# A change to a kernel

A Trainium2 kernel in Tile for eight cores. Each change is traced through the code before it is run; then its result is given, and at the end why.

## The inputs

From the reference program:

~~~python
D_MODEL = 1024
BATCH = 1
SEQ = 512
DEPTH = 2
N_META = 16
N_A_LAYERS = DEPTH // 2
N_B_LAYERS = DEPTH - N_A_LAYERS
POOL_WINDOWS = (2, 4, 8, 16)
POOL_GROUP = D_MODEL // len(POOL_WINDOWS)
SB_HEADS = 16
SB_HEAD_DIM = D_MODEL // SB_HEADS
Q_BLOCK = 128
PEER_HEADS = 8
PEER_N_KEYS = 128
PEER_N_EXPERTS = PEER_N_KEYS * PEER_N_KEYS
PEER_TOPK = 16
PEER_QUERY_DIM = 256
PEER_HALF = PEER_QUERY_DIM // 2
PEER_CHUNK = 16
EPS = 1e-6
kernel_name = "yoco_pool_stickbreak_peer"
_drawn_inputs = setup_float32
def setup_float32(seed: int = 0) -> dict:
    key = jax.random.key(0)
    ks = jax.random.split(key, 16)
    f = jnp.float32
    D = D_MODEL
    nrm = lambda k, shape, s: jax.random.normal(k, shape, f) * s
    return {
        "x": jax.random.normal(ks[0], (BATCH, SEQ, D), f),
        "meta_tokens": nrm(ks[1], (N_META, D), 1.0),
        "norm_mix": 1.0 + nrm(ks[2], (DEPTH, D), 0.02),
        "norm_ffn": 1.0 + nrm(ks[3], (DEPTH, D), 0.02),
        "pool_w": nrm(ks[4], (N_A_LAYERS, len(POOL_WINDOWS), POOL_GROUP, POOL_GROUP), POOL_GROUP ** -0.5),
        "pool_scale": 0.5 + nrm(ks[5], (N_A_LAYERS, D), 0.05),
        "kv_norm": 1.0 + nrm(ks[6], (D,), 0.02),
        "w_kv": nrm(ks[7], (D, 2 * D), D ** -0.5),
        "k_norm": 1.0 + nrm(ks[8], (SB_HEAD_DIM,), 0.02),
        "w_q": nrm(ks[9], (N_B_LAYERS, D, D), D ** -0.5),
        "q_norm": 1.0 + nrm(ks[10], (N_B_LAYERS, SB_HEAD_DIM), 0.02),
        "w_o": nrm(ks[11], (N_B_LAYERS, D, D), D ** -0.5),
        "peer_wq": nrm(ks[12], (DEPTH, D, PEER_HEADS * PEER_QUERY_DIM), D ** -0.5),
        "peer_keys": nrm(ks[13], (DEPTH, PEER_HEADS, 2, PEER_N_KEYS, PEER_HALF), PEER_HALF ** -0.5),
        "peer_u": nrm(ks[14], (DEPTH, PEER_N_EXPERTS, D), D ** -0.5),
        "peer_v": nrm(ks[15], (DEPTH, PEER_N_EXPERTS, D), 0.25),
    }
def setup_float32(seed=0):
    import zlib
    import numpy as np
    out = dict(_drawn_inputs(seed))
    spreads = {}
    factors = {'norm_mix': 2.785, 'kv_norm': 3.449, 'k_norm': 6.424, 'q_norm': 6.15}
    for name, (base, spread) in spreads.items():
        noise = np.random.default_rng([zlib.crc32(name.encode()), seed]).standard_normal(out[name].shape)
        drawn = base * np.exp(spread * noise) if base else spread * noise
        out[name] = __import__('jax').numpy.asarray(drawn.astype(out[name].dtype))
    for name, factor in factors.items():
        out[name] = (out[name] * factor).astype(out[name].dtype)
    return out
def setup_inputs():
    return {k: jnp.asarray(v).astype(jnp.bfloat16) for k, v in setup_float32(0).items()}
~~~

## The kernel

This version passes the check below.

~~~python
import numpy as np
import ml_dtypes
import concourse.bass as bass
from concourse import mybir
BF = mybir.dt.bfloat16
F32 = mybir.dt.float32
U32 = mybir.dt.uint32
AF = mybir.ActivationFunctionType
OP = mybir.AluOpType
AX = mybir.AxisListType
GROUPS = [list(range(8))]
NEG = -30000.0
EPS = 1e-6
WINDOWS = (2, 4, 8, 16)
ROWN = [16, 8, 5, 4, 3, 2, 2, 2]
NCAND = 50
TIE = 1e-4
def input_shard_spec():
    core = ("core_a", "core_b", "hbm")
    return {
        "peer_u": (None, core, None),
        "peer_v": (None, core, None),
        "w_q": (None, None, core),
    }
def _band_tables():
    band = np.zeros((8, 96, 4, 66), np.float32)
    rc = np.zeros((8, 66, 4), np.float32)
    for r in range(8):
        rows = {}
        for k in range(16):
            if r > 0:
                rows[16 + 64 * r - 16 + k] = k
            rows[k] = 80 + k
        for k in range(64):
            rows[16 + 64 * r + k] = 16 + k
        for c in range(66):
            pos = 16 + 64 * r + c if c < 64 else 2 * r + (c - 64)
            for g, w in enumerate(WINDOWS):
                cnt = min(pos + 1, w)
                for p in range(pos - cnt + 1, pos + 1):
                    band[r, rows[p], g, c] += 1.0
                band[r, rows[pos], g, c] -= cnt
                rc[r, c, g] = 1.0 / cnt
    return band, rc
def kernel(tc, ins, outs):
    from contextlib import ExitStack
    with ExitStack() as es:
        _body(tc, ins, outs, es)
def _body(tc, ins, outs, es):
    nc = tc.nc
    bf = ml_dtypes.bfloat16
    out = outs[0]
    pid = nc.sync.partition_id()
    consts = es.enter_context(tc.sbuf_pool(name="consts", bufs=1))
    big = es.enter_context(tc.sbuf_pool(name="big", bufs=1))
    wk = es.enter_context(tc.sbuf_pool(name="wk", bufs=1))
    st = es.enter_context(tc.sbuf_pool(name="st", bufs=2))
    un = es.enter_context(tc.sbuf_pool(name="un", bufs=3))
    ch = es.enter_context(tc.sbuf_pool(name="ch", bufs=2))
    dr = es.enter_context(tc.tile_pool(name="dr", bufs=2, space=bass.MemoryType.DRAM))
    mm = es.enter_context(tc.psum_pool(name="mm", bufs=2))
    ps = es.enter_context(tc.psum_pool(name="ps", bufs=4))
    ident = np.eye(128, dtype=np.float32)
    cb = np.zeros((128, 128 * 5), np.float32)
    cb[:, 0:128] = ident
    cb[:, 128:256] = np.arange(128)[None, :]
    cb[:, 256:384] = np.where(np.arange(128)[None, :] < np.arange(128)[:, None], 0.0, NEG)
    for a in range(2):
        cb[64 * a:64 * a + 64, 384 + 64 * a:384 + 64 * a + 64] = 1.0 / 64
    for k in range(128):
        u_, h_ = (k % 64) // 16, k % 8
        cb[k, 512 + u_ * 32 + h_ * 4:512 + u_ * 32 + h_ * 4 + 4] = 1.0
    qs_np = np.zeros((128, 17 + 8), np.float32)
    qm_np = np.zeros((16, 17 + 32), np.float32)
    for t in range(64):
        for hg in range(2):
            qs_np[hg * 64 + t, t // 4] = 1.0
            qs_np[hg * 64 + t, 17 + (t % 4) * 2 + hg] = 1.0
    for t in range(2):
        for hd in range(8):
            qm_np[t * 8 + hd, 16] = 1.0
            qm_np[t * 8 + hd, 17 + t * 8 + hd] = 1.0
    band_np, rc_np = _band_tables()
    cb_d = nc.inline_tensor(cb.astype(bf), name="c_bf")
    qs_d = nc.inline_tensor(qs_np, name="c_qs")
    qm_d = nc.inline_tensor(qm_np, name="c_qm")
    band_d = nc.inline_tensor(band_np.reshape(8, 96, 264).astype(bf), name="c_band")
    rc_d = nc.inline_tensor(rc_np.reshape(8, 264), name="c_rc")
    x = ins["x"]
    meta = ins["meta_tokens"]
    xin = wk.tile([96, 1024], BF, name="xin", tag="S1")
    hal = ((pid + 7) % 8) * 64 + 48
    nc.sync.dma_start(out=xin[16:80, :], in_=x[0, bass.ds(pid * 64, 64), :])
    nc.sync.dma_start(out=xin[0:16, :], in_=x[0, bass.ds(hal, 16), :])
    nc.scalar.dma_start(out=xin[80:96, :], in_=meta[:, :])
    xown = wk.tile([66, 1024], BF, name="xown", tag="act")
    nc.sync.dma_start(out=xown[0:64, :], in_=x[0, bass.ds(pid * 64, 64), :])
    nc.sync.dma_start(out=xown[64:66, :], in_=meta[bass.ds(pid * 2, 2), :])
    cbt = consts.tile([128, 640], BF, name="cbt")
    nc.scalar.dma_start(out=cbt[:], in_=cb_d[:, :])
    identb = cbt[:, 0:128]
    iota = cbt[:, 128:256]
    maskneg = cbt[:, 256:384]
    blk64 = cbt[:, 384:512]
    sel = cbt[:, 512:640]
    qs = consts.tile([128, 25], F32, name="qs")
    nc.gpsimd.dma_start(out=qs[:], in_=qs_d[:, :])
    qm = consts.tile([16, 49], F32, name="qm")
    nc.gpsimd.dma_start(out=qm[:], in_=qm_d[:, :])
    qsb = consts.tile([128, 17], BF, name="qsb")
    qmb = consts.tile([16, 17], BF, name="qmb")
    nc.gpsimd.tensor_copy(out=qsb[:], in_=qs[:, 0:17])
    nc.gpsimd.tensor_copy(out=qmb[:], in_=qm[:, 0:17])
    band = consts.tile([96, 4, 66], BF, name="band")
    nc.sync.dma_start(out=band[:], in_=band_d[bass.ds(pid, 1), :, :].rearrange("o p (g t) -> (o p) g t", g=4))
    rc = consts.tile([66, 4], F32, name="rc")
    nc.sync.dma_start(out=rc[:], in_=rc_d[bass.ds(pid, 1), :].rearrange("o (t g) -> (o t) g", g=4))
    mhalf = consts.tile([128, 1], F32, name="mhalf")
    nc.vector.memset(mhalf[:], -0.5)
    def bcast(ap1024, rows, name, tag):
        t = consts.tile([rows, 1024], BF, name=name, tag=tag)
        nc.gpsimd.dma_start(out=t[:], in_=ap1024.broadcast_to([rows, 1024]))
        return t
    g_mix0 = bcast(ins["norm_mix"][0:1, :], 96, "g_mix0", "gA")
    pw = wk.tile([128, 4, 2, 256], BF, name="pw", tag="split")
    nc.gpsimd.dma_start(out=pw[:], in_=ins["pool_w"][0].rearrange("g (k p) d -> p g k d", p=128))
    psc = wk.tile([66, 1024], BF, name="psc", tag="S2")
    nc.gpsimd.dma_start(out=psc[:], in_=ins["pool_scale"][0:1, :].broadcast_to([66, 1024]))
    g_ffn0 = bcast(ins["norm_ffn"][0:1, :], 66, "g_ffn0", "gC")
    def load_wq(layer, after=None, lazy=False):
        t = big.tile([128, 8, 2048], BF, name="wq", tag="wq")
        if after is not None:
            nc.gpsimd.tensor_copy(out=t[:, 0, 0:2048:512], in_=after[:, 0:4, 0, 0])
        src = ins["peer_wq"][layer].rearrange("(q d) n -> q d n", d=8)
        kt = wk.tile([128, 16, 128], BF, name="knat", tag="qT")
        nc.sync.dma_start(out=kt[:], in_=ins["peer_keys"][layer].rearrange("h p (m r) c -> (h p m) r c", r=16))
        def part(k):
            nc.sync.dma_start(out=t[:, :, 512 * k:512 * k + 512], in_=src[:, :, 512 * k:512 * k + 512])
        if lazy:
            return t, kt, part
        for k in range(4):
            part(k)
        return t, kt
    def load_v(layer, after=None):
        t = big.tile([128, 16, 1024], BF, name="vw")
        if after is not None:
            nc.gpsimd.tensor_copy(out=t[0:1, 0:16:4, 0:1], in_=after)
        src = ins["peer_v"][layer].rearrange("(i p) d -> p i d", p=128)
        for k in range(0, 16, 4):
            nc.sync.dma_start(out=t[:, k:k + 4, :], in_=src[:, k:k + 4, :])
        return t
    def load_u(layer, lazy=False):
        ut = big.tile([128, 4, 2048, 2], BF, name="ut", tag="ut")
        ut32 = ut[:].rearrange("q b e p -> q b (e p)").bitcast(F32)
        src = ins["peer_u"][layer].rearrange("(e r) (a f) -> a r e f", r=32, a=4)
        blocks = {}
        def part(k):
            t = blocks[k] = un.tile([128, 8, 256], BF, name="unat", tag="unat")
            for a in range(4):
                nc.sync.dma_start(out=t[32 * a:32 * a + 32, :, :], in_=src[a, :, 8 * k:8 * k + 8, :])
        def flip(k):
            t32 = blocks[k][:].rearrange("q e f -> q (e f)").bitcast(F32).rearrange("q (e c b) -> q e b c", e=8, b=4)
            o32 = ut32[:, :, 256 * k:256 * k + 256].rearrange("q b (e r) -> q e b r", e=8)
            for b in range(4):
                nc.vector.transpose(out=o32[:, :, b, :], in_=t32[:, :, b, :])
        if lazy:
            return ut, part, flip
        for k in range(8):
            part(k)
            flip(k)
        return ut
    def transpose_k(kt):
        t = wk.tile([128, 16, 128], BF, name="keysT", tag="keysT")
        tv = t[:].rearrange("c h n -> c (h n)").rearrange("c (q r) -> c r q", r=16)
        for b in range(2):
            p = ps.tile([128, 8, 128], BF, name="ps")
            for k in range(8):
                nc.tensor.transpose(p[:, k, :], kt[:, b * 8 + k, :], identb)
            nc.any.tensor_copy(out=tv[:, b * 8:(b + 1) * 8, :], in_=p[:])
        return t
    def rstd_of(src, rows, junk):
        ss = st.tile([rows, 1], F32, name="ss")
        nc.scalar.activation(junk[:], src, AF.Square, accum_out=ss[:])
        nc.vector.tensor_scalar(ss[:], ss[:], 1.0 / 1024, EPS, OP.mult, OP.add)
        r = st.tile([rows, 1], F32, name="rs")
        nc.gpsimd.tensor_tensor(out=r[:], in0=ss[:], in1=mhalf[0:rows, :], op=OP.pow)
        return r
    def rstd_sum(T, n=2):
        ss = st.tile([T, 1], F32, name="ss")
        nc.vector.reduce_sum(out=ss[:], in_=ssq[0:T, 0:n], axis=AX.X)
        nc.vector.tensor_scalar(ss[:], ss[:], 1.0 / 1024, EPS, OP.mult, OP.add)
        r = st.tile([T, 1], F32, name="rs")
        nc.gpsimd.tensor_tensor(out=r[:], in0=ss[:], in1=mhalf[0:T, :], op=OP.pow)
        return r
    def to_T(hn, T):
        p = ps.tile([128, 8, 128], BF, name="ps")
        for d in range(8):
            nc.tensor.transpose(p[:, d, 0:T], hn[:, d * 128:(d + 1) * 128], identb[0:T, 0:T])
        t = wk.tile([128, 8, T], BF, name="hnT", tag="hnT")
        nc.vector.tensor_copy(out=t[:], in_=p[:, :, 0:T])
        return t
    def allgather(dst, src, pattern="R p k t -> S p R k t"):
        with tc.collective(replica_groups=GROUPS, shared_outs=[dst], sems=1) as cc:
            (recv,) = cc.sems
            inc = cc.remote_dma_broadcast_einops(dst, src, remote_sem=recv, repeat=pattern)
            cc.wait_inc(recv, inc, acquire=[dst])
    def alltoall(dst, src, pattern="R p S f -> S p R f"):
        with tc.collective(replica_groups=GROUPS, shared_outs=[dst], sems=1) as cc:
            (recv,) = cc.sems
            inc = cc.remote_dma_broadcast_einops(dst, src, remote_sem=recv, rearrange=pattern)
            cc.wait_inc(recv, inc, acquire=[dst])
    u0, upart, flip = load_u(0, lazy=True)
    wq0, kn0, wpart = load_wq(0, lazy=True)
    for k in range(4):
        wpart(k)
    for k in range(3):
        upart(k)
    hn0 = wk.tile([96, 1024], BF, name="hn0", tag="hn")
    r0 = rstd_of(xin[:], 96, hn0)
    hf0 = wk.tile([96, 1024], F32, name="hf0", tag="qf")
    scratch = big.tile([96, 2, 1024], BF, name="vw")
    hl0 = scratch[:, 0]
    pooled = wk.tile([128, 2, 8, 66], BF, name="pooled", tag="hnT2")
    h = wk.tile([66, 1024], F32, name="h")
    ssq = wk.tile([66, 4], F32, name="ssq")
    hnj = wk.tile([66, 1024], BF, name="hnj", tag="rr")
    with tc.manual_schedule(engines={mybir.EngineType.PE, mybir.EngineType.DVE, mybir.EngineType.Activation}):
        pb, pm = {}, {}
        for s in range(7):
            if s < 4:
                g = s
                sl = slice(g * 256, g * 256 + 256)
                nc.vector.scalar_tensor_tensor(out=hf0[:, sl], in0=xin[:, sl], scalar=r0[:], in1=g_mix0[:, sl],
                                               op0=OP.mult, op1=OP.mult)
                nc.scalar.copy(hn0[:, sl], hf0[:, sl])
            if 1 <= s < 5:
                g = s - 1
                sl = slice(g * 256, g * 256 + 256)
                nc.vector.tensor_tensor(out=hl0[:, sl], in0=hf0[:, sl], in1=hn0[:, sl], op=OP.subtract)
                pb[g] = ps.tile([128, 2, 66], F32, name="ps")
                for k in range(2):
                    c0 = g * 256 + k * 128
                    nc.tensor.matmul(pb[g][:, k, :], lhsT=hn0[:, c0:c0 + 128], rhs=band[:, g, :], start=True, stop=False)
                    nc.tensor.matmul(pb[g][:, k, :], lhsT=hl0[:, c0:c0 + 128], rhs=band[:, g, :], start=False, stop=True)
                nc.scalar.copy(pooled[:, 0, 2 * g:2 * g + 2, :], pb[g][:])
            if 2 <= s < 6:
                g = s - 2
                nc.vector.tensor_tensor(out=pooled[:, 1, 2 * g:2 * g + 2, :], in0=pb[g][:],
                                        in1=pooled[:, 0, 2 * g:2 * g + 2, :], op=OP.subtract)
                pm[g] = ps.tile([66, 256], F32, name="ps")
                for k in range(4):
                    nc.tensor.matmul(pm[g][:], lhsT=pooled[:, k // 2, 2 * g + k % 2, :], rhs=pw[:, g, k % 2, :],
                                     start=(k == 0), stop=(k == 3))
            if s >= 3:
                g = s - 3
                sl = slice(g * 256, g * 256 + 256)
                tmp = st.tile([66, 256], F32, name="mixs")
                nc.vector.scalar_tensor_tensor(out=tmp[:], in0=pm[g][:], scalar=rc[:, g:g + 1], in1=psc[:, sl],
                                               op0=OP.mult, op1=OP.mult)
                eng = nc.gpsimd if g < 3 else nc.vector
                eng.tensor_tensor(out=h[:, sl], in0=tmp[:], in1=xown[:, sl], op=OP.add)
                nc.scalar.activation(hnj[:, sl], h[:, sl], AF.Square, accum_out=ssq[:, g:g + 1])
    early = transpose_k(kn0)
    todo = list(range(8))
    def turn(layer, n=1):
        for _ in range(n):
            if layer == 0 and todo:
                k = todo.pop(0)
                flip(k)
                if k + 3 < 8:
                    upart(k + 3)
    def fold_load():
        gl = consts.tile([18, 128], BF, name="gl")
        nc.sync.dma_start(out=gl[0:8, :], in_=ins["norm_mix"][1].rearrange("(k p) -> k p", p=128))
        nc.sync.dma_start(out=gl[8:16, :], in_=ins["kv_norm"].rearrange("(k p) -> k p", p=128))
        for a in range(2):
            nc.sync.dma_start(out=gl[16:17, a * 64:a * 64 + 64], in_=ins["q_norm"][0:1, :])
            nc.sync.dma_start(out=gl[17:18, a * 64:a * 64 + 64], in_=ins["k_norm"][:].unsqueeze(0))
        wqk = wk.tile([128, 2, 8, 128], BF, name="wqk", tag="keysT")
        wva = wk.tile([128, 8, 128], BF, name="wva", tag="hnT2")
        wqa = [wqk[:, 0], wqk[:, 1], wva[:]]
        wkv = ins["w_kv"].rearrange("(k p) c -> p k c", p=128)
        nc.sync.dma_start(out=wqa[0], in_=ins["w_q"][0].rearrange("(k p) c -> p k c", p=128))
        nc.sync.dma_start(out=wqa[1], in_=wkv[:, :, bass.ds(pid * 128, 128)])
        nc.sync.dma_start(out=wqa[2], in_=wkv[:, :, bass.ds(pid * 128 + 1024, 128)])
        return gl, wqa
    def fold(gl, wqa):
        pg = ps.tile([128, 18], BF, name="ps")
        nc.tensor.transpose(pg[:], gl[:], identb[0:18, 0:18])
        gT = consts.tile([128, 18], F32, name="gT")
        nc.vector.tensor_copy(out=gT[:], in_=pg[:])
        gqk = consts.tile([128, 1], F32, name="gqk")
        nc.vector.tensor_tensor(out=gqk[:], in0=gT[:, 16:17], in1=gT[:, 17:18], op=OP.mult)
        for m in range(3):
            gb = gT[:, (0 if m == 0 else 8):(8 if m == 0 else 16)].unsqueeze(2).to_broadcast([128, 8, 128])
            nc.vector.tensor_tensor(out=wqa[m], in0=wqa[m], in1=gb, op=OP.mult)
        return wqa, gqk
    later = {}
    def peer(layer, h, T, wq, knat, utiles, vw, gffn, done):
        NT = 8 * T
        fine = layer == 0
        hn = wk.tile([T, 1024], BF, name="hn", tag="hn")
        r = rstd_sum(T, 4 if fine else 2)
        every = wk.tile([128, 8, 8, T], BF, name="every", tag="every")
        hnT = hnT2 = None
        if fine:
            hf = wk.tile([T, 1024], F32, name="hf", tag="qf")
            hl = scratch[0:T, 1]
            hnT2 = wk.tile([128, 2, 8, T], BF, name="hnT2", tag="hnT2")
            half = lambda x, y: x.rearrange("t (q d) -> t q d", d=8)[:, :, 4 * y:4 * y + 4]
            with tc.manual_schedule(engines={mybir.EngineType.PE, mybir.EngineType.DVE, mybir.EngineType.Activation}):
                p = [ps.tile([128, 8, 128], BF, name="ps") for _ in range(2)]
                def turned(s_, y):
                    src = (hn[:], hl)[s_]
                    for d in range(4 * y, 4 * y + 4):
                        nc.tensor.transpose(p[s_][:, d, 0:T], src[:, d:1024:8], identb[0:T, 0:T])
                for y in range(2):
                    nc.vector.scalar_tensor_tensor(out=half(hf[:], y), in0=half(h[0:T, :], y), scalar=r[:],
                                                   in1=half(gffn[0:T, :], y), op0=OP.mult, op1=OP.mult)
                    nc.scalar.copy(half(hn[:], y), half(hf[:], y))
                    turned(0, y)
                for y in range(2):
                    nc.vector.tensor_tensor(out=half(hl, y), in0=half(hf[:], y), in1=half(hn[:], y), op=OP.subtract)
                    turned(1, y)
                nc.scalar.copy(hnT2[:, 0], p[0][:, :, 0:T])
                nc.vector.tensor_copy(out=hnT2[:, 1], in_=p[1][:, :, 0:T])
            allgather(every[:], hnT2[:, 0])
        else:
            hnT = wk.tile([128, 8, T], BF, name="hnT", tag="hnT")
            nc.vector.scalar_tensor_tensor(out=hn[:], in0=h[0:T, :], scalar=r[:], in1=gffn[0:T, :], op0=OP.mult, op1=OP.mult)
            p = ps.tile([128, 8, 128], BF, name="ps")
            for d in range(8):
                nc.tensor.transpose(p[:, d, 0:T], hn[:, d:1024:8], identb[0:T, 0:T])
            nc.vector.tensor_copy(out=hnT[:], in_=p[:, :, 0:T])
            allgather(every[:], hnT[:])
        keysT = early if fine else transpose_k(knat)
        with tc.manual_schedule(engines={mybir.EngineType.PE, mybir.EngineType.DVE, mybir.EngineType.Activation,
                                        mybir.EngineType.SP}):
            experts(layer, h, T, wq, keysT, utiles, vw, hnT, hnT2, every, done)
    def experts(layer, h, T, wq, keysT, utiles, vw, hnT, hnT2, every, done):
        fine = layer == 0
        ut = utiles
        act = wk.tile([128, 16, 8, T], BF, name="act", tag="act")
        wide = T == 64
        umm = {}
        made = []
        def unit():
            z = len(made)
            made.append(z)
            if wide:
                i, hf = z - z % 2, z % 2
                if hf == 0:
                    umm[0] = mm.tile([128, 2, 512], F32, name="mm")
                p = umm[0]
                for k in range(8):
                    nc.tensor.matmul(p[:, hf, :], lhsT=ut[:, k // 2, z * 128:(z + 1) * 128, k % 2],
                                     rhs=every[:, :, k, :], start=(k == 0), stop=(k == 7))
                if hf == 1:
                    nc.scalar.activation(act[:, i:i + 2, :, :].rearrange("j i r t -> j i (r t)"), p[:], AF.Gelu)
                return
            p = mm.tile([128, 2, 512], F32, name="mm")
            for hf in range(2):
                for k in range(8):
                    nc.tensor.matmul(p[:, hf, 0:264], lhsT=ut[:, k // 2, z * 128:(z + 1) * 128, k % 2],
                                     rhs=every[:, hf * 4:hf * 4 + 4, k, :], start=(k == 0), stop=(k == 7))
            nc.scalar.activation(act[:, z, :, :].rearrange("j (f r) t -> j f (r t)", f=2), p[:, :, 0:264], AF.Gelu)
        qT = wk.tile([128, 2, 2, 8, T], BF, name="qT", tag="qT")
        nt = 2 if fine else 1
        NQ = (T + 3) // 4
        sets = [(128, 4)] + ([(16, 1)] if fine else [])
        S = [wk.tile([128, 2, 4, 128], F32, name="S%d" % p_, tag="S%d" % p_) for p_ in (1, 2)]
        S = [[x[:, 0] for x in S], [x[:, 1] for x in S]]
        efs = [wk.tile([128, 4, 128], F32, name="e1f", tag="keysT"), wk.tile([128, 4, 128], F32, name="e2f", tag="qf")]
        es = [wk.tile([128, 2, 4, 128], BF, name="e1", tag="qT"), wk.tile([128, 2, 4, 128], BF, name="e2", tag="hn")]
        V = [[S[0]], [S[1]]]
        EF, EB = [efs], [es]
        if fine:
            mt = wk.tile([16, 1024], F32, name="mt", tag="split")
            cut = lambda o: [mt[:, o + 128 * p_:o + 128 * p_ + 128].unsqueeze(1) for p_ in range(2)]
            V[0].append(cut(0))
            V[1].append(cut(256))
            EF.append(cut(512))
            mb = mt[:, 768:1024].bitcast(BF).rearrange("m (y s j) -> m y s j", y=2, s=2)
            EB.append([mb[:, p_].unsqueeze(2) for p_ in range(2)])
            qz = wk.tile([128, 2, 2, 136], BF, name="qz")
            nc.gpsimd.memset(qz[:], 0.0)
        def query(p_, hb):
            p = ps.tile([128, 2, T], F32, name="ps")
            for hh in range(2):
                blk = (hb * 2 + hh) * 2 + p_
                for k in range(8 * nt):
                    nc.tensor.matmul(p[:, hh, :], lhsT=wq[:, k // nt, blk * 128:(blk + 1) * 128],
                                     rhs=hnT2[:, k % nt, k // nt, :] if fine else hnT[:, k, :],
                                     start=(k == 0), stop=(k == 8 * nt - 1))
            hs = slice(hb * 2, hb * 2 + 2)
            nc.scalar.copy(qT[:, 0, p_, hs, :], p[:])
            if fine:
                nc.vector.tensor_tensor(out=qT[:, 1, p_, hs, :], in0=p[:], in1=qT[:, 0, p_, hs, :], op=OP.subtract)
        def scores(p_):
            p = ps.tile([128, 4, 128], F32, name="ps")
            for hh in range(4):
                for hg in range(2):
                    hd = hg * 4 + hh
                    for s_ in range(nt):
                        nc.tensor.matmul(p[64 * hg:64 * hg + 64, hh, :], lhsT=qT[:, s_, p_, hd, 0:64],
                                         rhs=keysT[:, hd * 2 + p_, :], start=(s_ == 0), stop=(s_ == nt - 1))
            nc.scalar.copy(S[0][p_], p[:])
            if fine:
                for s_ in range(2):
                    nc.gpsimd.tensor_copy(out=qz[:, s_, p_, :].rearrange("c (h x) -> c h x", x=17)[:, :, 0:9:8],
                                          in_=qT[:, s_, p_, :, 64:66])
                pm = ps.tile([16, 128], F32, name="ps")
                for hd in range(8):
                    for s_ in range(2):
                        nc.tensor.matmul(pm[:], lhsT=qz[:, s_, p_, hd * 16:hd * 16 + 16], rhs=keysT[:, hd * 2 + p_, :],
                                         start=(hd + s_ == 0), stop=(hd + s_ == 8))
                nc.scalar.copy(V[0][1][p_], pm[:].unsqueeze(1))
        def small(shape, name, dt=F32):
            return [wk.tile([R, H] + shape, dt, name="%s%d" % (name, R)) for R, H in sets]
        v1, v2 = small([16], "v1"), small([16], "v2")
        x1, x2 = small([8], "x1", U32), small([8], "x2", U32)
        nm = [wk.tile([R, 2, H], F32, name="nm%d" % R) for R, H in sets]
        vs, xs = (v1, v2), (x1, x2)
        NS = range(len(sets))
        def maxes(p_):
            for g in NS:
                for hd in range(sets[g][1]):
                    nc.vector.max(out=vs[p_][g][:, hd, 0:8], in_=V[0][g][p_][:, hd, :])
                nc.vector.tensor_scalar(nm[g][:, 1 - p_], vs[p_][g][:, :, 0], -1.0, None, OP.mult)
        def exps(p_):
            for g in NS:
                for hd in range(sets[g][1]):
                    nc.scalar.activation(EF[g][p_][:, hd, :], V[0][g][p_][:, hd, :], AF.Exp, bias=nm[g][:, 1 - p_, hd:hd + 1])
        rr = wk.tile([128, NQ, 128], BF, name="rr", tag="rr")
        ed = dr.tile([2, T, 16, 128], BF, name="ed")
        if T % 4:
            nc.gpsimd.memset(rr[:, NQ - 1, :], 0.0)
        def ship(p_):
            ty = 1 - p_
            for g in NS:
                nc.scalar.copy(EB[g][p_][:, 0], EF[g][p_])
                nc.gpsimd.tensor_tensor(out=EB[g][p_][:, 1], in0=EF[g][p_], in1=EB[g][p_][:, 0], op=OP.subtract)
            for hg in range(2):
                nc.sync.dma_start(out=ed[ty, 0:64].rearrange("t (s h) j -> t s h j", s=2)[:, :, 4 * hg:4 * hg + 4, :],
                                  in_=es[p_][64 * hg:64 * hg + 64])
            if fine:
                for t in range(2):
                    nc.sync.dma_start(out=ed[ty, 64 + t].rearrange("(s h) j -> h s j", s=2), in_=mb[8 * t:8 * t + 8, p_])
        def fetch(p_):
            ty = 1 - p_
            for u in range(4):
                n = (T - u + 3) // 4
                sv = ed[ty, u:u + 4 * (n - 1) + 1:4, :, :]
                nc.sync.dma_start(out=rr[ty * 64 + u * 16:ty * 64 + u * 16 + 16, 0:n, :], in_=sv.rearrange("q r j -> r q j"))
        for hb in range(4):
            query(1, hb)
        scores(1)
        query(0, 0)
        maxes(1)
        query(0, 1)
        turn(layer)
        query(0, 2)
        turn(layer)
        exps(1)
        query(0, 3)
        scores(0)
        turn(layer)
        ship(1)
        unit()
        maxes(0)
        exps(0)
        for g in NS:
            for hd in range(sets[g][1]):
                nc.vector.scalar_tensor_tensor(out=EF[g][0][:, hd, :], in0=V[0][g][0][:, hd, :], scalar=v1[g][:, hd, 3:4],
                                               in1=EF[g][0][:, hd, :], op0=OP.is_lt, op1=OP.mult)
        ship(0)
        fetch(1)
        fetch(0)
        vw = vw(rr)
        for _ in range(5 if fine else 4):
            unit()
        for p_ in (1, 0):
            for g in NS:
                for hd in range(sets[g][1]):
                    nc.vector.match_replace(out=V[1][g][p_][:, hd, :], in_to_replace=vs[p_][g][:, hd, 0:8],
                                            in_values=V[0][g][p_][:, hd, :], imm_value=-3e38)
            for g in NS:
                for hd in range(sets[g][1]):
                    nc.vector.max(out=vs[p_][g][:, hd, 8:16], in_=V[1][g][p_][:, hd, :])
        turn(layer)
        cand = small([NCAND], "cand")
        ca, cb = small([NCAND], "ca"), small([NCAND], "cb")
        best = small([24], "best")
        off = 0
        for a, n in enumerate(ROWN):
            for g in NS:
                R, H = sets[g]
                nc.vector.tensor_tensor(out=cand[g][:, :, off:off + n], in0=v2[g][:, :, 0:n],
                                        in1=v1[g][:, :, a:a + 1].to_broadcast([R, H, n]), op=OP.add)
            off += n
        for g in NS:
            R, H = sets[g]
            nc.vector.tensor_tensor(out=cand[g][:, :, off:off + 8], in0=v1[g][:, :, 8:16],
                                    in1=v2[g][:, :, 0:1].to_broadcast([R, H, 8]), op=OP.add)
        each = [(g, hd) for g in NS for hd in range(sets[g][1])]
        for step, (src, dst) in enumerate(((cand, ca), (ca, cb), (cb, None))):
            for g, hd in each:
                nc.vector.max(out=best[g][:, hd, 8 * step:8 * step + 8], in_=src[g][:, hd, :])
            if dst is not None:
                for g, hd in each:
                    nc.vector.match_replace(out=dst[g][:, hd, :], in_to_replace=best[g][:, hd, 8 * step:8 * step + 8],
                                            in_values=src[g][:, hd, :], imm_value=-3e38)
        tau, rm, d1, z = small([], "tau"), small([], "rm"), small([16], "d1"), small([], "z")
        pk = [wk.tile([R, 2, 3, H, 4], F32, name="pk%d" % R) for R, H in sets]
        for g in NS:
            R, H = sets[g]
            nc.vector.tensor_tensor(out=d1[g][:], in0=best[g][:, :, 0:16], in1=best[g][:, :, 0:1].to_broadcast([R, H, 16]),
                                    op=OP.subtract)
            nc.vector.tensor_tensor(out=tau[g][:], in0=best[g][:, :, 15], in1=best[g][:, :, 16], op=OP.add)
            nc.vector.tensor_tensor(out=rm[g][:], in0=cand[g][:, :, 15], in1=cand[g][:, :, NCAND - 1], op=OP.max)
            nc.vector.tensor_scalar(rm[g][:], rm[g][:], 2.0, -TIE, OP.mult, OP.add)
            nc.vector.tensor_tensor(out=tau[g][:], in0=tau[g][:], in1=rm[g][:], op=OP.max)
            for ty, v in ((0, v1), (1, v2)):
                nc.vector.scalar_tensor_tensor(out=pk[g][:, ty, 0], in0=tau[g][:].unsqueeze(2).to_broadcast([R, H, 4]), scalar=0.5,
                                               in1=v[g][:, :, 0:4], op0=OP.mult, op1=OP.subtract)
                nc.vector.tensor_tensor(out=pk[g][:, ty, 1], in0=v[g][:, :, 0:4],
                                        in1=v[g][:, :, 0:1].to_broadcast([R, H, 4]), op=OP.subtract)
            nc.vector.tensor_tensor(out=pk[g][:, :, 0], in0=pk[g][:, :, 0],
                                    in1=nm[g][:].unsqueeze(3).to_broadcast([R, 2, H, 4]), op=OP.add)
            nc.vector.tensor_scalar(pk[g][:, :, 0], pk[g][:, :, 0], 1.0, None, OP.min)
            nc.scalar.activation(d1[g][:], d1[g][:], AF.Exp)
            nc.scalar.activation(pk[g][:, :, 0:2], pk[g][:, :, 0:2], AF.Exp)
        turn(layer)
        for p_ in (1, 0):
            for g in NS:
                for hd in range(sets[g][1]):
                    nc.vector.max_index(out=xs[p_][g][:, hd, :], in_max=vs[p_][g][:, hd, 0:8], in_values=V[0][g][p_][:, hd, :])
        pkm = [(wk.tile([128, 2, 8, 16], F32, name="pkm", tag="S1"), wk.tile([128, 2, 2, 8, 16], BF, name="pkb", tag="hnT"))]
        if fine:
            pkm.append((wk.tile([16, 2, 32, 4], F32, name="pkm", tag="S2"), wk.tile([16, 2, 2, 32, 4], BF, name="pkb16", tag="hnT2")))
        for g in NS:
            R, H = sets[g]
            for ty, xx in ((0, x1), (1, x2)):
                nc.vector.tensor_copy(out=pk[g][:, ty, 2], in_=xx[g][:, :, 0:4])
            nc.vector.reduce_sum(out=z[g][:], in_=d1[g][:], axis=AX.X)
            nc.vector.reciprocal(out=z[g][:], in_=z[g][:])
            nc.vector.tensor_tensor(out=pk[g][:, :, 1], in0=pk[g][:, :, 1],
                                    in1=z[g][:].unsqueeze(1).unsqueeze(3).to_broadcast([R, 2, H, 4]), op=OP.mult)
            nc.vector.memset(pk[g][:, 1, 1, :, 3:4], 0.0)
            M, q_ = (8, qs) if g == 0 else (32, qm)
            eng = nc.vector if g == 0 else nc.gpsimd
            mk = q_[:, 17:17 + M].unsqueeze(1).unsqueeze(3)
            eng.tensor_tensor(out=pkm[g][0][:], in0=pk[g][:, :, 0].rearrange("t y h a -> t y (h a)").unsqueeze(2).to_broadcast([R, 2, M, 4 * H]),
                              in1=mk.to_broadcast([R, 2, M, 4 * H]), op=OP.mult)
            for ty in range(2):
                eng.tensor_tensor(out=pkm[g][1][:, ty],
                                  in0=pk[g][:, ty, 1:3].rearrange("t k h a -> t k (h a)").unsqueeze(2).to_broadcast([R, 2, M, 4 * H]),
                                  in1=mk.to_broadcast([R, 2, M, 4 * H]), op=OP.mult)
        turn(layer)
        pkT = wk.tile([128, 2, 3, NQ], F32, name="pkT")
        def spread():
            pT = ps.tile([128, 6, 20], F32, name="ps")
            for ty in range(2):
                for k in range(3):
                    for g in NS:
                        w = pkm[g][0][:, ty] if k == 0 else pkm[g][1][:, ty, k - 1]
                        m = ((qs, qsb) if g == 0 else (qm, qmb))[k > 0]
                        nc.tensor.matmul(pT[:, 3 * ty + k, 0:NQ], lhsT=w.rearrange("t u m -> t (u m)"), rhs=m[:, 0:NQ],
                                         start=(g == 0), stop=(g == len(sets) - 1))
            nc.vector.tensor_copy(out=pkT[:].rearrange("q y k n -> q (y k) n"), in_=pT[:, :, 0:NQ])
        GG = big.tile([128, 2, 8 * 16 * T], BF, name="GG", tag="wq")
        HT = (0, 32, T)
        gview = [[GG[:, y, 128 * HT[x]:128 * HT[x + 1]].rearrange("j (c i t) -> j c i t", c=8, i=16) for x in range(2)]
                 for y in range(2)]
        Es, DO = {}, {}
        def prep(c):
            n = min(4, NQ - 4 * c)
            for ty in range(2):
                pp = ps.tile([128, 4, 128], F32, name="ps")
                nc.tensor.matmul(pp[:, 0:n, :], lhsT=sel[ty * 64:ty * 64 + 64, :], rhs=rr[ty * 64:ty * 64 + 64, 4 * c:4 * c + n, :],
                                 start=True, stop=True)
                E = ch.tile([128, 4, 128], F32, name="E%d" % ty)
                nc.scalar.copy(E[:, 0:n, :], pp[:, 0:n, :])
                Es[c, ty] = E
        def factors(c):
            n = min(4, NQ - 4 * c)
            for ty in range(2):
                O = ch.tile([128, 4, 128], BF, name="O%d" % ty)
                for q in range(n):
                    qq = 4 * c + q
                    nc.vector.tensor_scalar(O[:, q, :], iota, pkT[:, ty, 2, qq:qq + 1], pkT[:, ty, 1, qq:qq + 1],
                                            OP.is_equal, OP.mult)
                DO[c, ty] = O
            for ty in range(2):
                D = ch.tile([128, 4, 128], BF, name="D%d" % ty)
                for q in range(n):
                    qq = 4 * c + q
                    nc.vector.scalar_tensor_tensor(out=D[:, q, :], in0=Es[c, ty][:, q, :], scalar=pkT[:, ty, 0, qq:qq + 1],
                                                   in1=Es[c, ty][:, q, :], op0=OP.is_ge, op1=OP.mult)
                DO[c, ty] = (D, DO[c, ty])
        def gates(c):
            n = min(4, NQ - 4 * c)
            (D0, O0), (D1, O1) = DO[c, 0], DO[c, 1]
            for u in range(4):
                m = len([q for q in range(n) if (c * 4 + q) * 4 + u < T])
                if m == 0:
                    continue
                up = slice(32 * u, 32 * u + 32)
                pG = ps.tile([128, 4, 128], F32, name="ps")
                for q in range(m):
                    nc.tensor.matmul(pG[:, q, :], lhsT=D0[up, q, :], rhs=O0[up, q, :], start=True, stop=False,
                                     tile_position=(32 * u, 0))
                    nc.tensor.matmul(pG[:, q, :], lhsT=O1[up, q, :], rhs=D1[up, q, :], start=False, stop=True,
                                     tile_position=(32 * u, 0))
                x = 0 if c < 2 else 1
                t0 = c * 16 + u - HT[x]
                nc.scalar.copy(gview[0][x][:, :, :, t0:t0 + 4 * (m - 1) + 1:4].rearrange("j c i t -> j t (c i)"), pG[:, 0:m, :])
        def send(x):
            alltoall(GG[:, 1, 128 * HT[x]:128 * HT[x + 1]].rearrange("j (r f) -> j r f", r=8),
                     GG[:, 0, 128 * HT[x]:128 * HT[x + 1]].rearrange("j (c f) -> j c f", c=8))
        def weigh(x, i):
            nc.vector.tensor_tensor(out=act[:, i:i + 4, :, HT[x]:HT[x + 1]], in0=act[:, i:i + 4, :, HT[x]:HT[x + 1]],
                                    in1=gview[1][x][:, :, i:i + 4, :].rearrange("j r i t -> j i r t"), op=OP.mult)
        NC = (NQ + 3) // 4
        base = 10 if fine else 6
        steps = {base: [spread, lambda: prep(0)]}
        place = [base + (1 if fine else 2) + min(c, 3) for c in range(NC)]
        for c in range(NC):
            steps.setdefault(place[c], []).append(
                lambda c=c: (factors(c), prep(c + 1) if c + 1 < NC else None, gates(c)))
            if c == 1:
                steps[place[c]].append(lambda: send(0))
        early = [z for z in range(0, 12, 4)]
        steps[place[3]].append(lambda: send(1))
        steps[place[3]].append(lambda: [weigh(0, i) for i in early])
        for z in range(len(made), 16):
            unit()
            for f in steps.pop(z, []):
                f()
            if z in (base + 1, base + 2):
                turn(layer)
        for z in sorted(steps):
            for f in steps[z]:
                f()
        weigh(0, 12)
        for i in range(0, 16, 4):
            weigh(1, i)
        if fine:
            later[2] = fold_load()
            later[0] = load_u(1)
        YY = big.tile([128, 2, 4, 8, 2, T], BF, name="YY", tag="wq")
        ys, yr = YY[:, 0], YY[:, 1]
        def values(pc):
            p = [mm.tile([128, 2, 512], F32, name="mm") for _ in range(2)]
            n = [8 * (HT[x + 1] - HT[x]) for x in range(2)]
            for x in range(2):
                for dd in range(2):
                    d = 2 * pc + dd
                    for i in range(16):
                        nc.tensor.matmul(p[dd][:, x, 0:n[x]], lhsT=vw[:, i, d * 128:(d + 1) * 128],
                                         rhs=act[:, i, :, HT[x]:HT[x + 1]], start=(i == 0), stop=(i == 15))
            for dd in range(2):
                for x in range(2):
                    nc.scalar.copy(ys[:, pc, :, dd, HT[x]:HT[x + 1]], p[dd][:, x, 0:n[x]].rearrange("p (r t) -> p r t", r=8))
            alltoall(yr[:, pc].rearrange("p r k t -> p r (k t)"), ys[:, pc].rearrange("p r k t -> p r (k t)"))
        def total(pc):
            p = ps.tile([T, 2, 128], F32, name="ps")
            for dd in range(2):
                for s in range(8):
                    nc.tensor.matmul(p[:, dd, :], lhsT=yr[:, pc, s, dd, :], rhs=identb, start=(s == 0), stop=(s == 7))
            sl = slice(pc * 256, pc * 256 + 256)
            done(pc, sl, p[:].rearrange("t a b -> t (a b)"))
        values(0)
        if fine:
            later[1] = fold(*later[2])
        for pc in range(1, 4):
            values(pc)
            total(pc - 1)
        total(3)
    hn1 = wk.tile([66, 1024], BF, name="hn", tag="hn")
    def add0(pc, sl, p):
        nc.vector.tensor_tensor(out=h[:, sl], in0=h[:, sl], in1=p, op=OP.add)
        nc.scalar.activation(hn1[:, sl], h[:, sl], AF.Square, accum_out=ssq[:, pc:pc + 1])
    peer(0, h, 66, wq0, kn0, u0, lambda rr: load_v(0, rr[64:65, 0:4, 0:1]), g_ffn0, add0)
    wqa, gqk = later[1]
    nc.scalar.preload_act_table_set("natural_log_exp_and_others")
    hn = wk.tile([66, 1024], BF, name="hn", tag="hn")
    r = rstd_sum(66, 4)
    nc.vector.tensor_scalar(hn[:], h[:], r[:], None, OP.mult)
    hnT = to_T(hn, 66)
    every = wk.tile([128, 8, 8, 66], BF, name="every", tag="every")
    allgather(every[:], hnT[:])
    wo = wk.tile([128, 8, 1024], BF, name="wo", tag="act")
    nc.gpsimd.tensor_copy(out=wo[0:1, 0:1, 0:1], in_=every[0:1, 0:1, 0, 0:1])
    nc.sync.dma_start(out=wo[:], in_=ins["w_o"][0].rearrange("(k p) d -> p k d", p=128))
    wq1, kn1 = load_wq(1, every)
    v1_ = load_v(1, every[0:1, 0:4, 0, 0:1])
    att = wk.tile([128, 2592], BF, name="att", tag="rr")
    qTn, kTn, vT = att[:, 0:512], att[:, 512:1040], att[:, 1040:1568]
    vv = att[:, 1568:2080].rearrange("p (b e) -> p b e", b=4)
    oT = att[:, 2080:2592]
    vm = wk.tile([16, 128], BF, name="vm")
    qkp = mm.tile([128, 2, 512], F32, name="mm")
    kmp = ps.tile([128, 512], F32, name="ps")
    nrm = wk.tile([128, 1040], F32, name="nrm", tag="S1")
    parts = []
    for wi, p, rf, n, o in ((1, qkp[:, 0, :], lambda k: every[:, :, k, 0:64], 512, 16),
                            (1, kmp[:, 0:16], lambda k: every[:, :, k, 64:66], 16, 0),
                            (0, qkp[:, 1, :], lambda k: every[:, :, k, 0:64], 512, 528)):
        for k in range(8):
            nc.tensor.matmul(p, lhsT=wqa[wi][:, k, :], rhs=rf(k), start=(k == 0), stop=(k == 7))
        sq = wk.tile([128, 512], BF, name="qsq", tag=("S2", "hn")[len(parts) % 2])
        nc.scalar.activation(sq[:, 0:n], p, AF.Square)
        p2 = ps.tile([128, 512], F32, name="ps")
        nc.tensor.matmul(p2[:, 0:n], lhsT=blk64, rhs=sq[:, 0:n], start=True, stop=True)
        nc.vector.tensor_scalar(nrm[:, o:o + n], p2[:, 0:n], EPS, None, OP.add)
        parts.append((p, n, o, kTn[:, o:o + n] if wi else qTn, 1.0 if wi else gqk[:]))
    nc.scalar.activation(nrm[:], nrm[:], AF.Ln)
    nc.scalar.activation(nrm[:], nrm[:], AF.Exp, scale=-0.5)
    for p, n, o, dst, gain in parts:
        nc.vector.scalar_tensor_tensor(out=dst, in0=p, scalar=gain, in1=nrm[:, o:o + n], op0=OP.mult, op1=OP.mult)
    for lo_, n, rf in ((16, 512, lambda k: every[:, :, k, 0:64]), (0, 16, lambda k: every[:, :, k, 64:66])):
        p = ps.tile([128, 512], F32, name="ps")
        for k in range(8):
            nc.tensor.matmul(p[:, 0:n], lhsT=wqa[2][:, k, :], rhs=rf(k), start=(k == 0), stop=(k == 7))
        nc.scalar.copy(vT[:, lo_:lo_ + n], p[:, 0:n])
    pv = ps.tile([128, 5, 128], BF, name="ps")
    for b in range(4):
        nc.tensor.transpose(pv[:, b, :], vT[:, 16 + b * 128:16 + (b + 1) * 128], identb)
    nc.tensor.transpose(pv[0:16, 4, :], vT[:, 0:16], identb)
    nc.vector.tensor_copy(out=vv, in_=pv[:, 0:4, :])
    nc.vector.tensor_copy(out=vm[:], in_=pv[0:16, 4, :])
    for b in (3, 2, 1, 0):
        po = ps.tile([128, 128], F32, name="ps")
        for hd in range(2):
            hp = slice(hd * 64, hd * 64 + 64)
            n = 128 * (b + 1)
            nk = 16 + n
            qb = qTn[hp, b * 128:(b + 1) * 128]
            zx = mm.tile([128, 2, 512], F32, name="mm")
            nc.tensor.matmul(zx[:, 1, 0:16], lhsT=qb, rhs=kTn[hp, 0:16], start=True, stop=True)
            nc.tensor.matmul(zx[:, 0, 0:n], lhsT=qb, rhs=kTn[hp, 16:16 + n], start=True, stop=False)
            nc.tensor.matmul(zx[:, 0, n - 128:n], lhsT=identb, rhs=maskneg, start=False, stop=True)
            alt = (b * 2 + hd) % 2
            kc = wk.tile([128, 1060], F32, name="kc", tag=("S1", "S2")[alt])
            keep, cum = kc[:, 0:528], kc[:, 528:1060]
            nc.scalar.activation(keep[:, 16:nk], zx[:, 0, 0:n], AF.Sigmoid, scale=-0.125)
            nc.scalar.activation(keep[:, 0:16], zx[:, 1, 0:16], AF.Sigmoid, scale=-0.125)
            nc.gpsimd.memset(cum[:, nk:nk + 1], 1.0)
            nc.vector.tensor_tensor_scan(out=cum[:, 0:nk][:, ::-1], data0=keep[:, 0:nk][:, ::-1],
                                         data1=keep[:, 0:nk][:, ::-1], initial=1.0, op0=OP.mult, op1=OP.bypass)
            w = wk.tile([128, 528], BF, name="w", tag=("split", "qf")[alt])
            nc.vector.tensor_tensor(out=w[:, 0:nk], in0=cum[:, 1:nk + 1], in1=cum[:, 0:nk], op=OP.subtract)
            pw_ = ps.tile([128, 5, 128], BF, name="ps")
            wT = st.tile([128, 5, 128], BF, name="wT", tag="wT")
            nc.tensor.transpose(pw_[0:16, 4, :], w[:, 0:16], identb)
            for kb in range(b + 1):
                nc.tensor.transpose(pw_[:, kb, :], w[:, 16 + kb * 128:16 + (kb + 1) * 128], identb)
            nc.any.tensor_copy(out=wT[:, 0:b + 1, :], in_=pw_[:, 0:b + 1, :])
            nc.any.tensor_copy(out=wT[0:16, 4, :], in_=pw_[0:16, 4, :])
            nc.tensor.matmul(po[hp, :], lhsT=vm[:, hp], rhs=wT[0:16, 4, :], start=True, stop=False)
            for kb in range(b + 1):
                nc.tensor.matmul(po[hp, :], lhsT=vv[:, kb, hp], rhs=wT[:, kb, :], start=False, stop=(kb == b))
        nc.any.tensor_copy(out=oT[:, b * 128:(b + 1) * 128], in_=po[:])
    orc = wk.tile([128, 8, 64], BF, name="orc")
    alltoall(orc[:], oT.rearrange("p (s t) -> p s t", s=8))
    hn1 = wk.tile([66, 1024], BF, name="hn", tag="hn")
    for hf in range(2):
        p = ps.tile([64, 512], F32, name="ps")
        sl = slice(hf * 512, hf * 512 + 512)
        for k in range(8):
            nc.tensor.matmul(p[:], lhsT=orc[:, k, :], rhs=wo[:, k, sl], start=(k == 0), stop=(k == 7))
        nc.vector.tensor_tensor(out=h[0:64, sl], in0=h[0:64, sl], in1=p[:], op=OP.add)
        nc.scalar.activation(hn1[0:64, sl], h[0:64, sl], AF.Square, accum_out=ssq[0:64, hf:hf + 1])
    g_ffn1 = bcast(ins["norm_ffn"][1:2, :], 66, "g_ffn1", "gA")
    allh = big.tile([64, 4, 8, 256], BF, name="allh", tag="ut")
    ho = wk.tile([64, 4, 256], BF, name="ho", tag="S2")
    def add1(pc, sl, p):
        nc.vector.tensor_tensor(out=ho[:, pc, :], in0=h[0:64, sl], in1=p, op=OP.add)
        allgather(allh[:, pc], ho[:, pc, :], "R p f -> S p R f")
        nc.sync.dma_start(out=out[0, :, sl].rearrange("(r t) d -> t r d", t=64), in_=allh[:, pc])
    peer(1, h, 64, wq1, kn1, later[0], lambda rr: v1_, g_ffn1, add1)
~~~

## The check

Each version is built for the chip and then run in the instruction-level simulator with its race detector on. The run must end, and the outputs must be finite and agree with the reference within bounds. A version can fail by a data race, a semaphore race, a deadlock, NaN or inf, wrong values, a read of memory that it has not written, or a refusal by the build. The simulator fills memory that was never written with NaN and refuses most reads of bytes that still belong to an earlier tile. Tile gives a tile its slot at its first write; tiles of one tag take their slots in the order in which the code first writes them, while other ready work may be reordered; a deadlock over slots is found when the kernel is built. The race detector takes semaphore waits and drains, with what follows from them, as order. Queue order serves between TensorE's matmuls and transposes, except in the row-tile case below; on another engine it does not order a compute instruction's write after an earlier compute instruction's read, whatever the distance. It also counts as data races, when nothing orders them, two engines on one PSUM bank and 32-partition quadrant, reads included; two matmuls from different row tiles of one tiling mode into one bank and quadrant; and two Pool instructions in which different Q7 cores both read or both write the same 16 partitions, the cores being counted from each operand's start partition. A wait on an engine's compute instruction covers its earlier compute instructions. Most reads of SBUF or PSUM bytes last written under another tensor's name are refused, padding included.

## Change 1, to the kernel above

~~~diff
--- before.py
+++ after.py
@@ -461,12 +461,11 @@
         turn(layer)
         query(0, 2)
         turn(layer)
-        exps(1)
         query(0, 3)
         scores(0)
+        exps(1)
         turn(layer)
         ship(1)
-        unit()
         maxes(0)
         exps(0)
         for g in NS:
@@ -476,8 +475,7 @@
         ship(0)
         fetch(1)
         fetch(0)
-        vw = vw(rr)
-        for _ in range(5 if fine else 4):
+        for _ in range(8 if fine else 5):
             unit()
         for p_ in (1, 0):
             for g in NS:
@@ -531,6 +529,7 @@
             nc.scalar.activation(d1[g][:], d1[g][:], AF.Exp)
             nc.scalar.activation(pk[g][:, :, 0:2], pk[g][:, :, 0:2], AF.Exp)
         turn(layer)
+        vw = vw(rr)
         for p_ in (1, 0):
             for g in NS:
                 for hd in range(sets[g][1]):
~~~

### Trace

1. Hunks in order.
 - Hunk 1: `exps(1)` moves behind `query(0, 3)` and `scores(0)`. It reads S2 and `nm`, and writes `e2f` (tag qf). The single `unit()` after `ship(1)` is removed; it used `mm` PSUM, `ut`, `every` and `act`.
 - Hunk 2: `vw = vw(rr)` leaves its place behind `fetch(0)`. The unit loop goes from `5 if fine else 4` to `8 if fine else 5`.
 - Hunk 3: `vw = vw(rr)` returns after the turn that follows the `pk` exponentials. It touches the tag vw in `big`, Pool and the SP queue.

2. `exps(1)`: does anything it reads change in between? `scores(0)` writes `S[0][0]`, `V[0][1][0]`, `qz` part 0 and fresh `ps` tiles. `exps(1)` reads `V[0][g][1]` and `nm[g][:, 0]`, written by `scores(1)` and by `maxes(1)`, both still in front. Its output `e2f` shares tag qf with `hf`, whose last reads are the subtractions before the allgather. `ship(1)` reads `EF[g][1]` and still comes after `exps(1)`. The slot of `e1f` (keysT) is first written by `exps(0)`, after all of `scores(0)`'s matmuls have been traced. The order on Activation is consistent, and the move closes there.

3. Unit counts at layer 1 (T = 64, wide). Before: 1 + 4 = 5 units made, now 0 + 5 = 5. Units 0 to 4 leave one open `mm` pair, `umm[0]` for z = 4, which unit 5 completes in the tail loop. `len(made)` is 5 and base 6, as before. `later[0]` is a full `load_u(1)` traced earlier with all eight flips, so every column that unit 4 reads has a writer. Layer 1 is unchanged in what it needs.

4. Unit counts at layer 0 (T = 66). Before: 1 + 5 = units 0 to 5 ahead of the `match_replace` block. Now the loop makes units 0 to 7. Which columns of `ut` does each read? `lhsT=ut[:, k // 2, z * 128:(z + 1) * 128, k % 2]`:
 - z = 0 reads experts 0–127
 - z = 5 reads 640–767
 - z = 6 reads 768–895
 - z = 7 reads 896–1023

5. Who writes those columns? `flip(k)` writes `ut32[:, :, 256 * k:256 * k + 256]`. `ut32` merges (e p) and bitcasts each bf16 pair to one float32, so one column is one expert. Flip 0 gives experts 0–255, flip 2 gives 512–767, flip 3 gives 768–1023. Unit z therefore needs flip z // 2, and units 6 and 7 need flip 3.

6. How many flips have been traced when the loop begins? Layer 0 comes from `load_u(0, lazy=True)`, and the prologue calls only `upart(k)` for k = 0, 1, 2, with no `flip`. `turn` pops one k per call. Calls before the loop: after `query(0, 1)` k = 0, after `query(0, 2)` k = 1, after `exps(1)` k = 2. The fourth `turn(layer)`, with `flip(3)`, is written after both `match_replace` passes, behind the loop. In the old text only units 0 to 5 preceded it, exactly what flips 0 to 2 supply.

7. Could a dependency still bring flip 3 ahead of unit 6? Dependencies come from accesses traced so far, and PE and DVE are inside `manual_schedule`, so both run in written order. The matmuls of unit 6 have no earlier writer for columns 768–895. `flip(3)` is a later write to bytes already read, so it would be held behind those matmuls and not the reverse. `ut` is the first tile of its tag, and no other line (memset or load) fills it. The first such read is unit 6, k = 0, `ut[:, 0, 768:896, 0]`: never-written SBUF. Unit 7 follows with 896–1023. If the run went on, Gelu would carry NaN into `act[:, 6:8]` and then into `values`.

8. Remaining tail at layer 0: `len(made)` is 8 and the tail runs 8 to 15. Units 8 and 9 need flip 4 (turn 5), 10 and 11 flip 5 (turn 6). Units 12 and 13 need flip 6, from the turn at z = base + 1 = 11, and 14 and 15 need flip 7, at z = 12. Those all hold, and `base` = 10 is still ahead of `len(made)`.

9. The moved `vw(rr)`: Pool copies `rr[64:65, 0:4, 0:1]`, written by `fetch(0)` with ty = 1, so it is filled. The tag vw slot was held by `scratch`, whose last reads are the `hl` transposes, long past. The four SP loads now queue behind the uparts of turns 4 and 5. Those uparts wait only for flips already traced, so no cycle forms. `values` reads the new tile after all units, and the rebound `vw` is set by then. No fault here.

10. Weighing: the exponential move and the late value load both close. The unit loop outruns the flips by one block on every schedule, since `flip(3)` is traced later and is held behind unit 6's matmuls. Forecast: the version fails in layer 0 at unit 6, on a read of `ut` columns that nothing has written yet. The NaN that would follow in `act` is the consequence, not the first event.

Verdict before the run: it reads memory that it has not written, or goes out of bounds (chance of passing: 3 in 100).

### Result

The version read memory that it had not written, or went out of bounds.

~~~text
concourse.bass_interp.WorkerFailure: Worker process crashed during simulation: 1 (exit code 1), 2 (exit code 1), 3 (exit code 1), 4 (exit code 1), 5 (exit code 1), 6 (exit code 1), 7 (exit code 1), 8 (exit code 1)
Worker 1 raised RuntimeError: Attempt to read data for sbuf tensor ut_153 (id: 20) accessed memory that's uninitialized
(The other workers' errors are in this exception's `raised`, and on stderr.)
~~~

## Trying a fix

Step 6 finds it: `ut_153` is layer 0's `ut`, and the `range(8 if fine else 5)` loop reaches unit 6 before `flip(3)` is traced. The repair must put that flip ahead of unit 6; moving the fourth `turn(layer)` keeps all eight early units.

~~~diff
--- before.py
+++ after.py
@@ -476,4 +476,5 @@
         fetch(1)
         fetch(0)
+        turn(layer)
         for _ in range(8 if fine else 5):
             unit()
@@ -486,5 +487,4 @@
                 for hd in range(sets[g][1]):
                     nc.vector.max(out=vs[p_][g][:, hd, 8:16], in_=V[1][g][p_][:, hd, :])
-        turn(layer)
         cand = small([NCAND], "cand")
         ca, cb = small([NCAND], "ca"), small([NCAND], "cb")
~~~

Flips 0 to 3 now cover experts 0 to 1023, which units 0 to 7 read. Eight turns remain, so the later units keep their flips. `upart(3)` stands on SP before `ship(1)`, so `flip(3)` has its data; `upart(6)` follows `fetch(0)` and waits for that flip without a cycle. The remaining risk is a hidden fault in the late `vw(rr)` or the moved exponentials; both looked ordered. Chance of passing: 90 in 100.

The patched version passed the check.

The pass confirms that `flip(3)` ahead of the loop gives units 6 and 7 a writer in the simulator; the patched version was not run on a chip. It cures the fault and keeps all eight early units. It gives up the place of `flip(3)` behind the `match_replace` passes, which now follow it on DVE. A `turn(layer)` between units 5 and 6 would also serve. No run tested the late `vw(rr)` or the moved `exps(1)` alone.

## Why change 1 failed

The deciding rule comes from the code, and the message, which names an uninitialized read of `ut`, agrees with it: inside `manual_schedule` PE and DVE keep the written order, and a flip traced later is no producer for an earlier matmul. Before the change, stopping at unit 5 ahead of the fourth turn protected these lines. A chip would be harmed too, because the matmuls would take whatever SBUF held there as the `peer_u` weights (not run).

The trace in hindsight. The forecast before the change was run was right, and steps 5 to 7 decided it. The result settles the doubt of step 7, whether a dependency could bring `flip(3)` forward: it did not. The patched version keeps the moved `exps(1)` and `vw = vw(rr)`, so steps 2 and 9 hold for the simulator. The counts of steps 3 and 8 hold there as well: layer 1 keeps its 5 units, and at layer 0 units 8 to 15 find flips 4 to 7 in place.

To carry over. When units of work are moved ahead in a stream whose operand is filled piece by piece by interleaved calls, count the pieces written before the new place and compare them with the highest index that the moved units read.
